# A change to a kernel

A Trainium2 kernel in Tile. Each change is traced through the code before it is run; then its result is given, and at the end why.

## The inputs

From the reference program:

~~~python
D_MODEL = 2048
BATCH = 1
SEQ = 256
DEPTH = 2
RMS_EPS = 1e-6
Q_BLOCK = 128
SSD_HEADS = 32
SSD_HEAD_DIM = 64
SSD_WIDTH = SSD_HEADS * SSD_HEAD_DIM
SSD_GROUPS = 4
SSD_STATE = 128
SSD_CONV = 4
SSD_CHUNK = 128
SSD_CONV_CH = SSD_WIDTH + 2 * SSD_GROUPS * SSD_STATE
MLA_HEADS = 16
MLA_Q_RANK = 512
MLA_KV_RANK = 512
MLA_NOPE = 128
MLA_ROPE = 64
MLA_V = 128
MLA_WIDTH = MLA_HEADS * MLA_V
ROPE_THETA = 10000.0
SB_HEADS = 16
SB_HEAD_DIM = 128
SB_WIDTH = SB_HEADS * SB_HEAD_DIM
FFN_HIDDEN = -(-(8 * D_MODEL) // (3 * 256)) * 256
IN_SPLITS = (SSD_WIDTH, SSD_CONV_CH, SSD_HEADS, MLA_Q_RANK, MLA_KV_RANK, MLA_ROPE)
IN_WIDTH = sum(IN_SPLITS)
IN_OFFSETS = tuple(int(v) for v in np.cumsum(IN_SPLITS)[:-1])
MIX_WIDTH = SSD_WIDTH + MLA_WIDTH
N_EVEN = (DEPTH + 1) // 2
N_ODD = DEPTH // 2
kernel_name = 'hybrid_ssd_mla_stickbreaking_block'
_drawn_inputs = setup_inputs
def setup_inputs(seed: int = 0) -> dict:
    key = jax.random.key(seed)
    ks = jax.random.split(key, 24)
    f32 = jnp.float32
    def dense(k, shape, fan_in):
        return jax.random.normal(k, shape, f32) * fan_in ** -0.5
    def gain(k, shape):
        return 1.0 + 0.02 * jax.random.normal(k, shape, f32)
    dt0 = jnp.exp(jax.random.uniform(ks[6], (N_EVEN, SSD_HEADS), f32, math.log(1e-3), math.log(1e-1)))
    return {
        'x': jax.random.normal(ks[0], (BATCH, SEQ, D_MODEL), f32),
        'mix_norm': gain(ks[1], (DEPTH, D_MODEL)),
        'ffn_norm': gain(ks[2], (DEPTH, D_MODEL)),
        'w_in': dense(ks[3], (N_EVEN, D_MODEL, IN_WIDTH), D_MODEL),
        'conv_w': dense(ks[4], (N_EVEN, SSD_CONV, SSD_CONV_CH), SSD_CONV),
        'conv_b': 0.02 * jax.random.normal(ks[5], (N_EVEN, SSD_CONV_CH), f32),
        'dt_bias': dt0 + jnp.log(-jnp.expm1(-dt0)),
        'a_log': jnp.log(jax.random.uniform(ks[7], (N_EVEN, SSD_HEADS), f32, 1.0, 16.0)),
        'd_skip': gain(ks[8], (N_EVEN, SSD_HEADS)),
        'ssd_norm': gain(ks[9], (N_EVEN, SSD_WIDTH)),
        'q_norm': gain(ks[10], (N_EVEN, MLA_Q_RANK)),
        'kv_norm': gain(ks[11], (N_EVEN, MLA_KV_RANK)),
        'w_uq': dense(ks[12], (N_EVEN, MLA_Q_RANK, MLA_HEADS * (MLA_NOPE + MLA_ROPE)), MLA_Q_RANK),
        'w_ukv': dense(ks[13], (N_EVEN, MLA_KV_RANK, MLA_HEADS * (MLA_NOPE + MLA_V)), MLA_KV_RANK),
        'w_out_even': dense(ks[14], (N_EVEN, MIX_WIDTH, D_MODEL), MIX_WIDTH),
        'w_qkv': dense(ks[15], (N_ODD, D_MODEL, 3 * SB_WIDTH), D_MODEL),
        'w_out_odd': dense(ks[16], (N_ODD, SB_WIDTH, D_MODEL), SB_WIDTH),
        'w_gate': dense(ks[17], (DEPTH, D_MODEL, FFN_HIDDEN), D_MODEL),
        'w_up': dense(ks[18], (DEPTH, D_MODEL, FFN_HIDDEN), D_MODEL),
        'w_down': dense(ks[19], (DEPTH, FFN_HIDDEN, D_MODEL), FFN_HIDDEN),
        'final_norm': gain(ks[20], (D_MODEL,)),
    }
def setup_inputs(seed=0):
    import zlib
    import numpy as np
    out = dict(_drawn_inputs(seed))
    spreads = {}
    factors = {'ffn_norm': 3.23,
     'conv_b': 2.815,
     'd_skip': 26.902,
     'ssd_norm': 17.462,
     'q_norm': 8.0,
     'kv_norm': 8.0,
     'final_norm': 8.228}
    for name, (base, spread) in spreads.items():
        noise = np.random.default_rng([zlib.crc32(name.encode()), seed]).standard_normal(out[name].shape)
        drawn = base * np.exp(spread * noise) if base else spread * noise
        out[name] = jnp.asarray(drawn.astype(out[name].dtype))
    for name, factor in factors.items():
        out[name] = (out[name] * factor).astype(out[name].dtype)
    return out
~~~

## The kernel

This version passes the check below. Parts that the changes do not touch are left out, as marked.

~~~python
from contextlib import ExitStack, contextmanager, nullcontext
import concourse.bass as bass
import concourse.tile as tile
from concourse import mybir
from concourse.masks import make_identity
from concourse._compat import with_exitstack
F32 = mybir.dt.float32
F32R = mybir.dt.float32r
BF16 = mybir.dt.bfloat16
AF = mybir.ActivationFunctionType
ALU = mybir.AluOpType
AX = mybir.AxisListType
P = 128
D = 2048
KD = D // P
S = 256
EPS = 1e-6
SSD_W = 2048
HID = 5632
HT = HID // P
OFF_Z, OFF_XBC, OFF_DT, OFF_CQ, OFF_CKV, OFF_KR = 0, 2048, 5120, 5152, 5664, 6176
NEG = -1.0e30
class Slot:
    def __init__(self, raw, part):
        self.raw, self.part, self.last, self.readers = raw, part, None, []
        self.left = self.time = 0
    def used(self, product, time):
        self.last, self.time = product.ins, time
        self.left -= 1
class Trunk:
    def __init__(self, ctx, tc, ins, out):
        self.tc, self.nc, self.i, self.out = tc, tc.nc, ins, out
        ec = ctx.enter_context
        self.cp = ec(tc.tile_pool(name="const", bufs=1))
        self.sp = ec(tc.tile_pool(name="small", bufs=2))
        self.dp = ec(tc.tile_pool(name="scratch", bufs=1, space=bass.MemoryType.DRAM))
        self.weight_slots()
        self.ap = ec(tc.tile_pool(name="acts", bufs=42))
        ps = bass.MemoryType.PSUM
        self.pacc = ec(tc.tile_pool(name="pacc", bufs=1, space=ps))
        self.ptr = ec(tc.tile_pool(name="ptr", bufs=4, space=ps))
        self.banks = ["acc0", "acc1", "acc2", "acc3"]
        self.n = self.parts = 0
        self.cast = None
        self.pressing = []
        self.now, self.clock, self.tasks = 0, 0, []
        self.wprio = 100000
        tc.cur_priority = 10000000
    @contextmanager
    def priority(self, at):
        keep, self.tc.cur_priority = self.tc.cur_priority, at
        yield
        self.tc.cur_priority = keep
    @contextmanager
    def urgent(self):
        traced = self.nc.cur_bb.bb.instructions
        keep, self.tc.cur_priority = self.tc.cur_priority, self.URGENT
        last = traced[-1]
        yield
        self.tc.cur_priority = keep
        n = next(k for k in reversed(range(len(traced))) if traced[k] is last) + 1
        self.pressing.extend((self.parts, ins) for ins in traced[n:]
                             if ins.engine in (mybir.EngineType.Activation, mybir.EngineType.DVE))
    def after_urgent(self):
        order = ExitStack()
        for part, ins in self.pressing:
            if part <= self.parts - len(self.slots["wh"]):
                order.enter_context(self.tc.issue_after(ins))
        self.pressing = [p for p in self.pressing if p[0] > self.parts - len(self.slots["wh"])]
        return order
    def spawn(self, gen, rank=None):
        t = {"gen": gen, "wake": self.now, "done": False, "rank": rank or self.tc.cur_priority}
        self.tasks.append(t)
        self.advance(t)
        return t
    def advance(self, t):
        try:
            with self.priority(t["rank"]):
                t["wake"] = self.now + next(t["gen"])
        except StopIteration:
            t["done"] = True
            self.tasks.remove(t)
    def join(self, t):
        while not t["done"]:
            self.advance(t)
    def tick(self):
        self.now += 1
        ready = [t for t in self.tasks if t["wake"] <= self.now]
        for t in ready[:2]:
            if not t["done"]:
                self.advance(t)
    HIGH, LOW, SUMS = 4, 6, 2
    def weight_slots(self):
        nc, n = self.nc, self.HIGH + self.LOW + self.SUMS
        base = -(-nc.sbuf_base // 256) * 256
        nc.alloc_sbuf_tensor("arena", [P, n * 2048 + 4096], F32, align_bytes=256)
        self.slots = {"wh": [], "w": [], "wsum": []}
        for k in range(n):
            tag = "wh" if k < self.HIGH else "w" if k < self.HIGH + self.LOW else "wsum"
            at = lambda name, shape, dt, o=0: nc.alloc_sbuf_tensor_at(name, shape, dt, offset=base + 8192 * k + o)
            part = at(f"{tag}{k}", [P, 4, 512], F32R).ap()
            raw = None if tag == "wh" else at(f"{tag}{k}", [P, 4, 512], F32).ap()
            self.slots[tag].append(Slot(raw, part))
        at = lambda name, shape, q=0: nc.alloc_sbuf_tensor_at(
            name, shape, F32, offset=base + 8192 * n + 2048 * q).ap()
        self.more_high = [self.slots["wh"].pop()]
        self.xres = at("xres", [P, 2, D])
        self.saved = [self.dp.tile([P, 2, 512], F32, name=f"saved{j}") for j in range(4)]
        self.lent = []
        for k in range(2):
            lent = lambda dt: nc.alloc_sbuf_tensor_at(
                f"lent{k}", [P, 4, 512], dt, offset=base + 8192 * (n + k)).ap()
            self.lent.append(Slot(lent(F32), lent(F32R)))
        self.spare = [at(f"spare{q}", [P, 512], q) for q in range(8)]
    def wsum(self):
        return self.wtile("wsum")
    def wtile(self, tag="w"):
        slot = min((s for s in self.slots[tag] if s.left == 0), key=lambda s: s.time)
        slot.readers, slot.left = [], -1
        return slot
    def filled(self, slot, *writers):
        if slot.last is not None:
            for ins in writers:
                self.tc.add_manual_dep(ins, slot.last.name, mybir.DependencyInfo(
                    mybir.DependencyClass.Sync, mybir.DependencyReason.DATA), reason="the low part's last product")
    def overwrite(self, slot, ins, kind=mybir.DependencyClass.NoSync):
        for r in slot.readers:
            self.tc.add_manual_dep(ins, r.name, mybir.DependencyInfo(
                kind, mybir.DependencyReason.DATA), reason="the tile's sums")
    def high(self):
        slot = self.slots["wh"].pop(0)
        self.slots["wh"].append(slot)
        return slot.part
    def nm(self, s):
        self.n += 1
        return f"{s}_{self.n}"
    def s2(self, shape, dt=F32):
        return self.ap.tile([P, *shape], dt, name=self.nm("s2"), tag="s2")
    def small(self, shape, tag, dt=F32, bufs=2):
        return self.sp.tile(shape, dt, name=self.nm(tag), tag=tag, bufs=bufs)
    def acc(self, shape):
        b = self.banks.pop(0)
        self.banks.append(b)
        return self.pacc.tile([P, *shape], F32, name=self.nm("acc"), tag=b, bufs=1)
    def tr(self, shape):
        return self.ptr.tile([P, *shape], F32, name=self.nm("tr"), tag="tr")
    def at(self, shape):
        return self.ptr.tile([P, *shape], F32, name=self.nm("at"), tag="tr")
    def constants(self):
        nc, i = self.nc, self.i
        c = lambda shape, name, dt=F32: self.cp.tile(shape, dt, name=name)
        c([P, 48], "filler")
        rows_m, rows_a, rows_b = self.s2([P])[:32], self.s2([P])[:56], self.s2([P])[:120]
        with self.priority(0):
            nc.sync.dma_start(rows_m, i["mix_norm"].rearrange("l (k p) -> (l k) p", p=P))
        for c in (0, 256):
            with self.priority(0):
                nc.sync.dma_start(self.xres[:, :, c:c + 256],
                                  i["x"][0, :, c:c + 256].rearrange("(t p) d -> p t d", p=P))
        for j in range(1, 4):
            with self.priority(self.wprio + 1000 * j - 500):
                nc.sync.dma_start(self.xres[:, :, j * 512:(j + 1) * 512],
                                  i["x"][0, :, j * 512:(j + 1) * 512].rearrange("(t p) d -> p t d", p=P))
        with self.priority(self.wprio + 3500):
            self.small_loads(rows_a, rows_b)
        with self.priority(self.wprio + 6500):
            self.wdt = []
            for q in range(4):
                w = self.s2([4, 96])
                rows = slice(q * 512, (q + 1) * 512)
                for c0, c1, off in ((0, 32, OFF_DT), (32, 96, OFF_KR)):
                    nc.sync.dma_start(w[:, :, c0:c1],
                                      i["w_in"][0, rows, off:off + c1 - c0].rearrange("(k p) n -> p k n", p=P))
                self.wdt.append(w)
        with self.priority(1):
            self.constant_tiles(rows_m, rows_a, rows_b)
    def small_loads(self, rows_a, rows_b):
        nc, i = self.nc, self.i
        c = lambda shape, name, dt=F32: self.cp.tile(shape, dt, name=name)
        for r0, r1, name in ((0, 32, "ffn_norm"), (32, 48, "ssd_norm"), (48, 52, "q_norm"), (52, 56, "kv_norm")):
            nc.gpsimd.dma_start(rows_a[r0:r1], i[name].rearrange("l (k p) -> (l k) p", p=P))
        nc.gpsimd.dma_start(rows_b[0:96], i["conv_w"].rearrange("e j (k p) -> (e j k) p", p=P))
        nc.gpsimd.dma_start(rows_b[96:120], i["conv_b"].rearrange("e (k p) -> (e k) p", p=P))
        self.hp = c([P, 3, 32], "hp")
        for r, name in enumerate(("dt_bias", "a_log", "d_skip")):
            nc.gpsimd.dma_start(self.hp[:, r, :], i[name][0:1, :].partition_broadcast(P))
        self.rope = c([P, 2, 2, 32], "rope")
        nc.gpsimd.dma_start(self.rope, i["rope"].rearrange("(t p) c d -> p t c d", p=P))
    def constant_tiles(self, rows_m, rows_a, rows_b):
        nc = self.nc
        c = lambda shape, name, dt=F32: self.cp.tile(shape, dt, name=name)
        self.ident = c([P, P], "ident")
        make_identity(nc, self.ident)
        warm = self.small([P, 1], "warm")
        nc.scalar.activation(warm, self.ident[:, 0:1], AF.Exp)
        self.ident_r = c([P, P], "ident_r", F32R)
        nc.gpsimd.dma_start(self.ident_r.bitcast(F32), self.ident)
        self.identb = c([P, P], "identb", BF16)
        make_identity(nc, self.identb)
        ones = self.s2([P])
        nc.gpsimd.memset(ones, 1.0)
        self.tri_u = c([P, P], "tri_u")
        nc.gpsimd.affine_select(self.tri_u, ones, [[1, P]], ALU.is_ge, 0.0, base=0, channel_multiplier=-1)
        tri_l = self.s2([P])
        nc.gpsimd.affine_select(tri_l, ones, [[-1, P]], ALU.is_ge, 0.0, base=0, channel_multiplier=1)
        self.tri_l, self.ones_r = c([P, P], "tri_l", F32R), c([P, P], "ones_r", F32R)
        nc.gpsimd.tensor_copy(self.tri_l, tri_l)
# ... lines 208 to 211 left out
        self.cmask = c([P, P], "cmask", BF16)
        nc.gpsimd.affine_select(self.cmask, zero, [[-1, P]], ALU.is_ge, NEG, base=0, channel_multiplier=1)
        self.vm, self.va, self.vb = c([P, 32], "vm"), c([P, 56], "va"), c([P, 120], "vb")
        self.g_mix = (self.vm[:, 0:16], self.vm[:, 16:32])
# ... lines 216 to 220 left out
    def vectors(self, rows, v):
        m = rows.shape[0]
        pt = self.tr([m])
        self.nc.tensor.transpose(pt, rows, self.ident[:m, :m])
        self.nc.vector.tensor_copy(v, pt)
    def rstd(self, ssq, n):
        nc = self.nc
        sh = [P, 2]
        v, y, r = self.small(sh, "rsv"), self.small(sh, "rsy"), self.small(sh, "rstd", bufs=8)
        nc.vector.tensor_scalar(v, ssq, 1.0 / n, EPS, op0=ALU.mult, op1=ALU.add)
        self.newton(v, y, r)
        return r
    def newton(self, v, y, r):
        nc = self.nc
        nc.scalar.activation(y, v, AF.Sqrt)
        nc.vector.reciprocal(y, y)
        if v.shape[1] == 1:
            nc.vector.scalar_tensor_tensor(r, y, v, y, op0=ALU.mult, op1=ALU.mult)
        else:
            nc.vector.tensor_tensor(r, y, y, op=ALU.mult)
            nc.vector.tensor_tensor(r, r, v, op=ALU.mult)
        nc.vector.tensor_scalar(r, r, -0.5, 1.5, op0=ALU.mult, op1=ALU.add)
        nc.vector.tensor_tensor(r, r, y, op=ALU.mult)
    def square_sum(self, src, col):
        junk = self.s2([512])
        self.nc.scalar.activation(junk[:, :src.shape[-1]], src, AF.Square, accum_out=col)
    def split(self, hi, lo, src, weight=False):
        nc = self.nc
        cast = nc.scalar.copy(hi, src).ins
        if weight:
            if self.cast is not None:
                self.tc.add_manual_dep(cast, self.cast.name, mybir.DependencyInfo(
                    mybir.DependencyClass.NoSync, mybir.DependencyReason.DATA), reason="weight tiles in order")
            self.cast = cast
        return nc.vector.tensor_tensor(lo, src, hi.bitcast(F32), op=ALU.subtract).ins
    def transpose(self, out, src):
        if src.dtype == F32R:
            self.nc.tensor.transpose(out.bitcast(F32R), src, self.ident_r)
        else:
            self.nc.tensor.transpose(out, src, self.ident)
    def transpose_split(self, src, res, g=None, wait=3, rank=None):
        for k2 in range(2):
            yield wait if k2 == 0 else 1
            pt = self.tr([2, S])
            for k in range(2):
                for t in range(2):
                    self.transpose(pt[:, k, t * P:(t + 1) * P], src(t, 2 * k2 + k))
            hi, lo = self.s2([2, S], F32R), self.s2([2, S], F32R)
            if g is None:
                with self.urgent() if rank == self.URGENT else self.priority(rank or self.tc.cur_priority):
                    self.split(hi, lo, pt)
            else:
                with self.urgent() if rank == self.URGENT else self.priority(rank or self.tc.cur_priority):
                    gk = [g[:, kk:kk + 1] for kk in (2 * k2, 2 * k2 + 1)]
                    for k in range(2):
                        act = self.nc.scalar.activation(hi[:, k], pt[:, k], AF.Copy, scale=gk[k])
                    for k in range(2):
                        dve = self.nc.vector.scalar_tensor_tensor(lo[:, k], pt[:, k], gk[k], hi[:, k].bitcast(F32),
                                                                  op0=ALU.mult, op1=ALU.subtract)
                self.lo = dve.ins
                if rank and rank >= 99000 and k2 == 0:
                    self.first = [act.ins, dve.ins]
            res.append((hi, lo))
    def transpose_plain(self, src, res, wait=4):
        for k2 in range(2):
            yield wait if k2 == 0 else 1
            pt = self.tr([2, S])
            for k in range(2):
                for t in range(2):
                    self.nc.tensor.transpose(pt[:, k, t * P:(t + 1) * P], src(t, 2 * k2 + k), self.ident)
            o = self.s2([2, S])
            self.nc.vector.tensor_copy(o, pt)
            res.append(o)
    def evac(self, ps, func=AF.Copy, scale=None):
        res = []
        for t in range(2):
            o = self.s2([512])
            with self.urgent():
                if scale is None:
                    self.nc.scalar.copy(o, ps[t])
                else:
                    self.nc.scalar.activation(o, ps[t], func, scale=scale[:, t:t + 1])
            res.append(o)
        return res
    def load_split(self, view, nk, n):
        nc = self.nc
        for k0 in range(0, nk, 4):
            k1 = min(nk, k0 + 4)
            res = []
            with self.priority(self.wprio):
                self.wprio += 1000
                slot = self.wtile()
                w, wl = slot.raw, slot.part
                self.filled(slot, *[nc.sync.dma_start(dst, src).ins for dst, src in view(w, k0, k1)])
                self.parts += 1
                order = self.after_urgent()
                for ins in self.first if self.wprio <= 105000 else ():
                    order.enter_context(self.tc.issue_after(ins))
                wh, slot.left = self.high(), 2 * (k1 - k0)
                step = 1 if self.wprio < 102000 else 2 if self.wprio < 106000 else k1 - k0
                for c in range(0, k1 - k0, step):
                    d = c + step
                    self.last_split = self.split(wh[:, c:d, :n], wl[:, c:d, :n], w[:, c:d, :n], True)
                for k in range(k0, k1):
                    res.append((wh[:, k - k0, :n], wl[:, k - k0, :n], slot))
                order.close()
            yield from res
    @staticmethod
    def cols(wd, c0, n=512, r0=0, first=False):
        def view(w, k0, k1):
            step = 2 if first and k0 == 0 else k1 - k0
            for k in range(k0, k1, step):
                yield (w[:, k - k0:k - k0 + step, :n],
                       wd[r0 + k * P:r0 + (k + step) * P, c0:c0 + n].rearrange("(k p) n -> p k n", p=P))
        return view
    def project(self, xT, view, nk, n=512, done=None, stagger=0):
        nc = self.nc
        ps = [self.acc([n]) for _ in range(2)]
        def unit(k, t, hi, lo, wh, wl, slot):
            ts = slice(t * P, (t + 1) * P)
            nc.tensor.matmul(ps[t], hi[:, ts], wh, start=k == 0, stop=False)
            self.clock += 1
            slot.used(nc.tensor.matmul(ps[t], hi[:, ts], wl, start=False, stop=False), self.clock)
            nc.tensor.matmul(ps[t], lo[:, ts], wh, start=False, stop=k == nk - 1)
        held = []
        for k, w in enumerate(self.load_split(view, nk, n)):
            ops = (*xT(k), *w)
            unit(k, 0, *ops)
            if k < nk - stagger:
                unit(k, 1, *ops)
            else:
                held.append((k, ops))
            self.tick()
        if done:
            done(0, ps[0])
        for k, ops in held:
            unit(k, 1, *ops)
        if done:
            done(1, ps[1])
        return ps
    def operand_tile(self, st, k, t):
        return tuple(o[:, t * P:(t + 1) * P] for o in self.pairs(st["xT"])(k))
    def pairs(self, blocks):
        def get(k):
            task, res = blocks[k // 4]
            self.join(task)
            hi, lo = res[k % 4 // 2]
            return hi[:, k % 2], lo[:, k % 2]
        return get
    def norm_block(self, st, j, g, wait=2, rank=None, blocks=False, spill=None, pause=2):
        x, res = self.xres, []
        def gen():
            yield from self.transpose_split(
                lambda t, k: x[:, t, j * 512 + k * P:j * 512 + (k + 1) * P], res, g[:, 4 * j:4 * j + 4], wait, rank)
            if j == 2:
                st["lo"] = self.lo
            for t in range(2):
                self.square_sum(x[:, t, j * 512:(j + 1) * 512], st["ssq"][:, t, j:j + 1])
            if spill is not None:
                self.nc.gpsimd.dma_start(spill[j], x[:, :, j * 512:(j + 1) * 512])
        st["xT"].append((self.spawn(gen()), res))
        if blocks and j == 1:
            self.make_sums(st, pause)
    def make_sums(self, st, pause):
        def gen():
            yield pause
            yield from self.operand_sums(st)
        st["late"] = self.spawn(gen())
    def operand_sums(self, st):
        sub = lambda o, p, q: self.nc.vector.tensor_tensor(o, p, q, op=ALU.subtract)
        add = lambda o, p, q: self.nc.vector.tensor_tensor(o, p, q, op=ALU.add)
        s1, s2, s3, s4 = ([self.s2([4, P])] * 2 for _ in range(4))
        at = lambda s, k: s[0][:, 2 * k:2 * k + 2]
        for task, _ in st["xT"][:2]:
            self.join(task)
        raw = {}
        for j in range(2):
            for k, (hi, lo) in enumerate(st["xT"][j][1]):
                raw[j, k] = self.s2([2, S])
                add(raw[j, k], hi.bitcast(F32), lo.bitcast(F32))
# ... lines 401 to 408 left out
        for n, a in ((5, s1), (6, s2), (7, s3), (3, s4)):
# ... lines 410 to 412 left out
            st["S"].append((hi, lo))
        st["plain"] = True
    def more_sums(self, st):
        sub = lambda o, p, q: self.nc.vector.tensor_tensor(o, p, q, op=ALU.subtract)
        add = lambda o, p, q: self.nc.vector.tensor_tensor(o, p, q, op=ALU.add)
        yield 40
        self.join(st["xT"][2][0])
        a = {}
        for j, (hi, lo) in enumerate(st["xT"][2][1]):
            r = self.s2([2, S])
            add(r, hi.bitcast(F32), lo.bitcast(F32))
            a.update({(t, j): r[:, :, t * P:(t + 1) * P] for t in range(2)})
        yield 1
        s12, s34 = self.s2([4, P]), self.s2([4, P])
        s1, s2, s3, s4 = s12[:, :2], s12[:, 2:], s34[:, :2], s34[:, 2:]
        add(s1, a[1, 0], a[1, 1])
        sub(s2, s1, a[0, 0])
        sub(s3, a[0, 0], a[1, 0])
        sub(s4, a[0, 1], s2)
        for s in (s12, s34):
            yield 1
            hi, lo = self.s2([4, P], F32R), self.s2([4, P], F32R)
            self.split(hi, lo, s)
            st["N"].append((hi, lo))
    def norm_operand(self, st, j, g):
        x = self.xres
        def squares():
            for t in range(2):
                self.square_sum(x[:, t, j * 512:(j + 1) * 512], st["ssq"][:, t, j:j + 1])
        self.operand_block(st, j, lambda t, k: x[:, t, j * 512 + k * P:j * 512 + (k + 1) * P],
                           g[:, 4 * j:4 * j + 4], squares, 9)
    def norm_begin(self):
        return {"ssq": self.small([P, 2, 4], "ssq"), **self.operand()}
    def norm_end(self, st, n=D):
        for task, _ in st["xT"]:
            self.join(task)
        s = self.small([P, 2], "ssqs")
        self.nc.vector.tensor_reduce(s, st["ssq"], AX.X, ALU.add)
        return self.rstd(s, n)
    def load_residual(self, src):
        for j in range(4):
            self.nc.gpsimd.dma_start(self.xres[:, :, j * 512:(j + 1) * 512], src(j))
    def add_tile(self, t, c, j, scale=None):
        nc, xs = self.nc, self.xres[:, t, j * 512:(j + 1) * 512]
        with self.urgent():
            if scale is None:
                nc.vector.tensor_tensor(xs, c, xs, op=ALU.add)
            else:
                nc.vector.scalar_tensor_tensor(xs, c, scale[:, t:t + 1], xs, op0=ALU.mult, op1=ALU.add)
    def add_residual(self, ps, j):
        for t in range(2):
            self.add_tile(t, ps[t], j)
    def project_residual(self, st, view, scale=None, done=None):
        nc, x = self.nc, self.xres
        def add(n):
            def take(t, c, s):
                if "residual" in st:
                    for task, _ in st["xT"]:
                        self.join(task)
                    self.join(st["residual"])
                nc.vector.tensor_tensor(s, c, s, op=ALU.add)
                self.add_tile(t, s, n, scale() if scale else None)
            return take
        for n in (0, 2):
            self.pair(st, view(n), view(n + 1), add(n), add(n + 1), self.HALF if n else self.LATE)
            if done:
                done(n)
                done(n + 1)
    URGENT = 50000
    def operand(self):
        return {"xT": [], "A": {}, "S": [], "N": []}
    def operand_block(self, st, j, src, g, then=None, wait=1):
        nc = self.nc
        def gen():
            res = []
            for t in range(2):
                yield 2 if t == 0 else 1
                pt = self.tr([4, P])
                for k in range(4):
                    nc.tensor.transpose(pt[:, k], src(t, k), self.ident)
                r = self.s2([4, P])
                with self.urgent():
                    nc.vector.tensor_tensor(r, pt, g.unsqueeze(2).to_broadcast([P, 4, P]),
                                            op=ALU.mult)
                res.append(r)
            if then:
                then()
            yield wait
            self.operand_ready(st, j, res, 1)
        st["xT"].append((self.spawn(gen()), None))
    def operand_ready(self, st, j, res, pace=0):
        nc = self.nc
        nc = self.nc
        st["A"][j] = res
        if len(st["A"]) < 2:
            return
        (a11, a21), (a12, a22) = st["A"][0], st["A"][1]
        sub = lambda o, p, q: nc.vector.tensor_tensor(o, p, q, op=ALU.subtract)
        def paced():
            if not pace:
                return nullcontext()
            return self.tc.issue_after(self.last_split)
        def gen():
            s1, s2, s4 = (self.s2([4, P]) for _ in range(3))
            with paced():
                nc.vector.tensor_tensor(s1, a21, a22, op=ALU.add)
                sub(s2, s1, a11)
            yield pace
            with paced():
                sub(a21, a11, a21)
                sub(s4, a12, s2)
            for n, a in enumerate((a11, a12, a22, s1, s2, a21, s4)):
                yield pace
                hi, lo = self.s2([4, P], F32R), self.s2([4, P], F32R)
                with paced():
                    self.split(hi, lo, a)
                st["S"].append((hi, lo))
        if pace:
            st["paced"] = self.spawn(gen())
        else:
            for _ in gen():
                pass
    def wload(self, view, k0):
        w = self.wtile()
        with self.priority(self.wprio):
            self.wprio += 100
            self.filled(w, *[self.nc.sync.dma_start(dst, src).ins for dst, src in view(w.raw, k0, k0 + 4)])
        return w
    def wsplit(self, w, uses, n=4, *kind):
        wh, wl = self.high()[:, :n], w.part[:, :n]
        self.parts += 1
        with self.priority(self.wprio), self.after_urgent():
            self.wprio += 100
            self.last_split = self.split(wh, wl, w.raw[:, :n], True)
        self.overwrite(w, self.last_split, *kind)
        w.left = uses
        return wh, wl, w
    def wsub(self, o, p, q, so=None, sp=None, sq=None, after=None):
        half = lambda w, n: w.raw if n is None else w.raw[:, 2 * n:2 * n + 2]
        with self.priority(self.wprio), self.tc.issue_after(after) if after else nullcontext():
            self.wprio += 100
            ins = self.nc.vector.tensor_tensor(half(o, so), half(p, sp), half(q, sq), op=ALU.subtract).ins
        for w in (p, q):
            w.readers.append(ins)
        if not o.readers:
            self.filled(o, ins)
    HALF = ("M1", "M5", "c0", "M3", "M6", "M2", "M4", "M7", "c2", "c1", "c3")
    MORE = ("M1", "M5", "c2", "t1", "t2", "t4", "n0", "n2", "n4", "M3", "M6", "M2", "t3", "M4", "n1", "M7", "n3", "c3")
    LATE = ("M1", "M5", "M3", "M6", "M2", "M7", "M4", "c0", "c1", "c2", "c3")
    def pair(self, st, va, vb, left, right, order=HALF, after=None):
        nc = self.nc
        raw = {}
        def load(*ms):
            for m in ms:
                v = (va, vb)[int(m[2]) - 1 if m[0] == "b" else int(m[1]) % 2]
                raw[m] = self.wload(v, 4 * int(m[1]) - 4 if m[0] == "b" else 8 + int(m[1]) // 2 * 4)
        load("b11", "b12", "b22")
        b11, b12, b22 = (raw[m] for m in ("b11", "b12", "b22"))
        src = {"M1": b11, "M3": b22, "M7": b12}
# ... lines 572 to 584 left out
        ps = {n: self.pacc.tile([P, 512], F32, name=self.nm("acc"), tag=b, bufs=1)
              for n, b in (("z", z), ("p3", p3), ("p2", p2), ("p4", p4))}
        todo = {"z": 7, "p3": 5, "p2": 3, "p4": 3} if more else {"z": 5, "p3": 4, "p2": 3, "p4": 3}
        started, kept = set(), {}
        def mm(b, x, y, stop=False):
            m = nc.tensor.matmul(ps[b], x, y, start=b not in started, stop=stop, skip_group_check=True)
            started.add(b)
            return m
        def add(b, x, w, keep=None):
# ... lines 594 to 619 left out
        def ops(m):
            if "plain" in st and m in ("M1", "M2", "M4"):
                return [self.operand_tile(st, k + 4 * (m != "M1"), m == "M4") for k in range(4)]
            return [tuple(o[:, k] for o in st["S"][place[m]]) for k in range(4)]
        keeps = [m for m in ("M1", "M5", "M6", "M7") if not more or m in ("M6", "M7")]
        def more_ops(m):
            if m in ("M1", "M2", "M4"):
                return [self.operand_tile(st, k + 8 + 2 * (m != "M1"), m == "M4") for k in range(2)]
            n = (5, 6, 7, 3).index(int(m[1]))
            return [tuple(o[:, n % 2 * 2 + k] for o in st["N"][n // 2]) for k in range(2)]
        def halves(w, *ms):
            wh, wl, slot = w
            for n, part in enumerate(ms):
                if part is None:
                    continue
                m, keep = part
                at = slice(2 * n, 2 * n + 2)
                add(bank[m], more_ops(m), (wh[:, at], wl[:, at], slot), keep and m)
# ... lines 638 to 692 left out
    def residual_back(self):
        for j in range(4):
            yield 12 if j == 0 else 6
            self.nc.gpsimd.dma_start(self.xres[:, :, j * 512:(j + 1) * 512], self.saved[j])
    def residual_away(self):
        for j in range(4):
            yield 4
            self.nc.gpsimd.dma_start(self.saved[j], self.xres[:, :, j * 512:(j + 1) * 512])
    def lend(self):
        for slot, tag in zip(self.lent, ("wsum", "w")):
            slot.time = self.clock
            self.slots[tag].append(slot)
    def ffn(self, layer, st, gain_next):
# ... lines 706 to 709 left out
        def left(t, c, s):
            nonlocal rstd
            if rstd is None:
                rstd = self.norm_end(st)
            nc.vector.tensor_tensor(s, c, s, op=ALU.add)
            nc.scalar.activation(s, s, AF.Silu, scale=rstd[:, t:t + 1])
            h[t] = s
        def right(t, c, s):
            nc.vector.tensor_tensor(s, c, s, op=ALU.add)
            nc.vector.scalar_tensor_tensor(h[t], s, rstd[:, t:t + 1], h[t], op0=ALU.mult, op1=ALU.mult)
            words = self.s2([512], F32R)
            nc.gpsimd.dma_start(words.bitcast(F32), h[t])
            h[t] = words
        def gate_up(n):
            self.pair(st, self.cols(wg, n * 512), self.cols(wu, n * 512), left, right,
                      self.MORE if n >= 3 else self.HALF, None if n else "lo")
            res = []
            return self.spawn(self.transpose_split(
                lambda t, k, h=tuple(h): h[t][:, k * P:(k + 1) * P], res, wait=10 if n < HID // 512 - 1 else 6, rank=self.URGENT)), res
        def down(act, n0, n):
            ps = self.project(self.pairs(act), self.cols(wd, n * 512, r0=n0 * 512), 4 * len(act))
            for t in range(2):
                with self.urgent():
                    s = self.s2([512])
                    nc.scalar.copy(s, ps[t])
                nc.gpsimd.dma_start(self.saved[n][:, t], s, accum_op=ALU.add)
# ... lines 736 to 758 left out
        return nst
    def final(self, n, aT, view, nk):
        nc, x = self.nc, self.xres
        if n == 0:
# ... lines 763 to 770 left out
        js = slice(n * 512, (n + 1) * 512)
        def done(t, ps):
            xs, sq = x[:, t, js], self.ssq[t]
            nc.vector.tensor_tensor(xs, ps, xs, op=ALU.add)
            self.square_sum(xs, sq[:, n:n + 1])
            o = self.s2([512])
            (nc.vector if n == 3 else nc.gpsimd).tensor_tensor(o, xs, self.fg[n], op=ALU.mult)
            self.xg[t].append(o)
            if n == 2:
                nc.vector.tensor_reduce(sq[:, 4:5], sq[:, 0:3], AX.X, ALU.add)
                nc.vector.tensor_scalar(sq[:, 4:5], sq[:, 4:5], 1.0 / D, EPS, op0=ALU.mult, op1=ALU.add)
            if n < 3:
                return
            v, y, r = (self.small([P, 1], "fin" + q) for q in "vyr")
            nc.vector.tensor_scalar(v, sq[:, 3:4], 1.0 / D, sq[:, 4:5], op0=ALU.mult, op1=ALU.add)
            self.newton(v, y, r)
            for j in range(4):
                xj = self.xg[t][j]
                if j < 2:
                    nc.vector.tensor_scalar(xj, xj, r, None, op0=ALU.mult)
                else:
                    nc.scalar.activation(xj, xj, AF.Copy, scale=r)
                (nc.sync if j < 2 else nc.scalar).dma_start(self.out[0, t * P:(t + 1) * P,
                                                                     j * 512:(j + 1) * 512], xj)
        self.project(aT, view, nk, done=done, stagger=8 if n == 3 else 0)
# ... lines 796 to 799 left out
        cols = lambda part, g: self.cols(wq, part * 2048 + g * 512)
# ... lines 801 to 822 left out
        st = self.norm_begin()
# ... lines 824 to 826 left out
    def norm_next(self, st, n, g):
        if n < 2:
            self.norm_operand(st, n, g)
        else:
            self.norm_block(st, n, g, 2 if n == 2 else 6, self.URGENT)
            if n == 2:
                st["more"] = self.spawn(self.more_sums(st))
    def out_tiles(self, g):
        if g < 2:
            return [self.s2([4, P]) for _ in range(2)]
        return [(self.s2([2, S], F32R), self.s2([2, S], F32R)) for _ in range(2)]
    def out_head(self, g, o, h, po):
        if g < 2:
            for t in range(2):
                self.nc.scalar.copy(o[t][:, h], po[:, t * P:(t + 1) * P])
        else:
            self.split(o[h // 2][0][:, h % 2], o[h // 2][1][:, h % 2], po)
# ... lines 844 to 857 left out
    def residual_late(self, st):
        while not all(t["done"] for t, _ in st["xT"]):
            yield 1
        self.load_residual(lambda j: self.saved[j])
    def operand_late(self, st, wait):
        yield wait
        for j in range(2):
            self.join(st["xT"][j][0])
        self.operand_ready(st, 1, st["A"][1], 1)
    def scaled(self, st, func=AF.Copy):
        nc = self.nc
        def to(res):
            def take(t, c, s):
                if "rstd" not in st:
                    st["rstd"] = self.norm_end(st)
                nc.vector.tensor_tensor(s, c, s, op=ALU.add)
                nc.scalar.activation(s, s, func, scale=st["rstd"][:, t:t + 1])
                res[t] = s
            return take
        return to
    def stick_weights(self, qk, res, half):
        nc = self.nc
        N = 3 * P
        yield 5
        for t, _ in qk:
# ... lines 883 to 903 left out
        def parted(e):
            eh, el = self.s2([N], F32R), self.s2([N], F32R)
            with self.urgent():
                self.split(eh, el, e)
            return eh, el
# ... lines 909 to 926 left out
        xT = self.pairs(st["xT"])
# ... lines 928 to 983 left out
        st = self.norm_begin()
# ... lines 985 to 987 left out
    def dt_and_krope(self, rstd, xT):
# ... lines 989 to 1007 left out
        pt = self.tr([2, 96])
# ... lines 1009 to 1014 left out
        v, e, d, s2, q = (self.s2([2, 32]) for _ in range(5))
# ... lines 1016 to 1021 left out
        nc.vector.tensor_tensor(s2, e, e, op=ALU.mult)
# ... lines 1023 to 1046 left out
        pt = self.tr([P])
# ... lines 1048 to 1050 left out
        self.acs_rows = self.dp.tile([64, P], F32, name="acs_rows")
# ... lines 1052 to 1116 left out
        pt = self.tr([4, P])
# ... lines 1118 to 1121 left out
    def ssd_group(self, g, conv, cconv, cb, xdt, y):
        nc = self.nc
        hs = slice(8 * g, 8 * g + 8)
        bc = lambda ap: ap.unsqueeze(2).to_broadcast([P, 8, 64])
        v3 = lambda ap: ap.rearrange("p (h d) -> p h d", d=64)
        yield 1
        self.join(cb)
# ... lines 1129 to 1146 left out
        self.join(conv[0])
        xT, cT = conv[1], cconv[1]
        yield 3 if g else 6
        for t in range(2):
            pt = self.tr([512])
            for k in range(4):
                nc.tensor.transpose(pt[:, k * P:(k + 1) * P], xT[k // 2][:, k % 2, t * P:(t + 1) * P], self.ident)
            nc.vector.tensor_tensor(v3(xdt[t]), v3(pt), bc(self.dt[:, t, hs]), op=ALU.mult)
            nc.vector.tensor_tensor(v3(y[t]), v3(pt), bc(self.hp[:, 2, hs]), op=ALU.mult)
            yield 1
        xd = self.s2([512])
        nc.gpsimd.tensor_tensor(v3(xd), v3(xdt[0]), bc(self.edec[:, 0, hs]), op=ALU.mult)
        yield 6
        pst = self.at([512])
        nc.tensor.matmul(pst, self.b0[:, g], xd, start=True, stop=True)
        st = self.s2([512])
        nc.scalar.copy(st, pst)
        for c in range(2):
            yield 2
            py = self.at([512])
            for h in range(8):
                ds = slice(h * 64, (h + 1) * 64)
                nc.tensor.matmul(py[:, ds], rows[c, h // 4][:, h % 4], xdt[c][:, ds], start=True, stop=True)
            nc.vector.tensor_tensor(y[c], y[c], py, op=ALU.add)
        yield 2
        po = self.at([512])
        nc.tensor.matmul(po, cT[g // 2][:, g % 2, P:S], st, start=True, stop=True)
        yo = self.s2([512])
        nc.vector.tensor_tensor(v3(yo), v3(po), bc(self.edec[:, 1, hs]), op=ALU.mult)
        nc.gpsimd.tensor_tensor(y[1], y[1], yo, op=ALU.add)
    def mla_group(self, g, cq, ckv, oT):
        nc, i = self.nc, self.i
        wuq = i["w_uq"][0].rearrange("(k p) (h c) -> p k h c", p=P, c=192)
        wkv = i["w_ukv"][0].rearrange("(k p) (h c) -> p k h c", p=P, c=256)
        h0 = 4 * g
        def heads(wd, c0, n):
            def view(w, k0, k1):
                for k in range(k0, k1):
                    yield (w[:, k - k0, :4 * n].rearrange("p (h c) -> p h c", c=n),
                           wd[:, k, h0:h0 + 4, c0:c0 + n])
            return view
        def to_T(ps):
            raw, res = self.evac(ps), []
            return self.spawn(self.transpose_plain(lambda t, k: raw[t][:, k * P:(k + 1) * P], res), self.URGENT), res
        qp = self.evac_rope(self.project(cq, heads(wuq, 128, 64), 4, 256))
        q = to_T(self.project(cq, heads(wuq, 0, 128), 4))
        k = to_T(self.project(ckv, heads(wkv, 0, 128), 4))
        v = self.evac(self.project(ckv, heads(wkv, 128, 128), 4))
        o, left = self.out_tiles(g), [0, 1, 2, 3]
        def done(h):
            left.remove(h)
            if g < 2 and not left:
                with self.priority(10000000):
                    self.operand_ready(oT, g, o, 1)
        tasks = [self.spawn(self.mla_head(h, qp, q, k, v, g, o, 2 + 4 * h, done), self.URGENT) for h in range(4)]
        oT["xT"].append((self.spawn(self.wait_all(tasks)), o))
    def wait_all(self, tasks):
        yield 1 << 30
        for t in tasks:
            self.join(t)
    def evac_rope(self, ps):
        nc = self.nc
        rp, res = self.s2([2, 4, 64]), []
        qp = self.s2([2, 4, 64])
        for t in range(2):
            nc.scalar.copy(qp[:, t], ps[t])
            self.apply_rope(rp[:, t], qp[:, t], t, 4)
        def gen():
            yield 7
            pt = self.tr([2, S])
            for h in range(2):
                for t in range(2):
                    nc.tensor.transpose(pt[:, h, t * P:(t + 1) * P],
                                        rp[:, t, 2 * h:2 * h + 2].rearrange("p a d -> p (a d)"), self.ident)
            o = self.s2([2, S])
            nc.vector.tensor_copy(o, pt)
            res.append(o)
        return self.spawn(gen(), self.URGENT), res
    def mla_head(self, h, qp, q, k, v, g, o, wait, done):
        nc = self.nc
        scale = 192 ** -0.5
        yield wait
        for t, _ in (qp, q, k):
            self.join(t)
        qpT, qT, kT = qp[1][0][:, h // 2], q[1][h // 2][:, h % 2], k[1][h // 2][:, h % 2]
        sc = self.at([3 * P])
        for q0, q1, c0, ks in ((0, P, 0, P), (P, S, P, S)):
            dst = sc[:, c0:c0 + ks]
            nc.tensor.matmul(dst, qT[:, q0:q1], kT[:, 0:ks], start=True, stop=False)
            nc.tensor.matmul(dst, qpT[:, q0:q1], self.kpeT[:, h % 2, 0:ks], start=False, stop=False)
            nc.tensor.matmul(dst[:, ks - P:ks], self.identb, self.cmask, start=False, stop=True)
        mx, sm = self.small([P, 2], "mx"), self.small([P, 2], "sm")
        p = self.s2([3 * P])
        regs = (slice(0, P), slice(P, 3 * P))
        for t in range(2):
            nc.vector.tensor_reduce(mx[:, t:t + 1], sc[:, regs[t]], AX.X, ALU.max)
        nc.vector.tensor_scalar(mx, mx, -scale, None, op0=ALU.mult)
        for t in range(2):
            nc.scalar.activation(p[:, regs[t]], sc[:, regs[t]], AF.Exp, scale=scale, bias=mx[:, t:t + 1],
                                 accum_out=sm[:, t:t + 1])
        nc.vector.reciprocal(sm, sm)
# ... lines 1248 to 1250 left out
        pt = self.tr([3 * P])
        for b in range(3):
            nc.tensor.transpose(pt[:, b * P:(b + 1) * P], p[:, b * P:(b + 1) * P], self.ident)
        pT = self.s2([3 * P])
        nc.scalar.copy(pT, pt)
        yield 4
        cs = slice(h * P, (h + 1) * P)
# ... lines 1258 to 1262 left out
    def run(self):
        nc, i = self.nc, self.i
        self.constants()
        st = self.norm_begin()
        for j in range(4):
            self.norm_block(st, j, self.g_mix[0], 0 if j == 0 else 4 * j - 3, 100000 + 1000 * j - 400)
        self.join(st["xT"][0][0])
        st = self.even(st)
        st = self.ffn(0, st, self.g_mix[1])
        st = self.stick(st)
        self.ffn(1, st, None)
@with_exitstack
def trunk_kernel(ctx, tc, ins, out):
    with tc.manual_schedule(engines={mybir.EngineType.PE}):
        Trunk(ctx, tc, ins, out).run()
_INS = ["x", "mix_norm", "ffn_norm", "w_in", "conv_w", "conv_b", "dt_bias", "a_log", "d_skip", "ssd_norm",
        "q_norm", "kv_norm", "w_uq", "w_ukv", "w_out_even", "w_qkv", "w_out_odd", "w_gate", "w_up", "w_down",
        "final_norm"]
def rope_table():
    import numpy as np
    half = 32
    inv = np.float32(10000.0) ** (-np.arange(half, dtype=np.float32) / np.float32(half))
    ang = np.arange(S, dtype=np.float32)[:, None] * inv[None, :].astype(np.float32)
    return np.ascontiguousarray(np.stack([np.cos(ang), np.sin(ang)], axis=1).astype(np.float32))
def kernel(**inputs):
# ... lines 1288 to 1292 left out
    for name in _INS + ["rope"]:
        a = rope_table() if name == "rope" else np.ascontiguousarray(inputs[name])
        arrays[f"in_{name}_dram"] = a
        args[name] = nc.dram_tensor(f"in_{name}_dram", a.shape, mybir.dt.from_np(a.dtype), kind="ExternalInput").ap()
    out = nc.dram_tensor("out_0_dram", (1, S, D), F32, kind="ExternalOutput").ap()
# ... lines 1298 to 1302 left out
~~~

## The check

Each version is built for the chip and then run in the instruction-level simulator with its race detector on. The run must end, and the outputs must be finite and agree with the reference within bounds. A version can fail by a data race, a semaphore race, a deadlock, NaN or inf, wrong values, a read of memory that it has not written, or a refusal by the build. The simulator fills memory that was never written with NaN and refuses most reads of bytes that still belong to an earlier tile. Tile gives a tile its slot at its first write; tiles of one tag take their slots in the order in which the code first writes them, while other ready work may be reordered; a deadlock over slots is found when the kernel is built.

## Change 1, to the kernel above

~~~diff
--- before.py
+++ after.py
@@ -119,10 +119,7 @@
         slot.readers, slot.left = [], -1
         return slot
     def filled(self, slot, *writers):
-        if slot.last is not None:
-            for ins in writers:
-                self.tc.add_manual_dep(ins, slot.last.name, mybir.DependencyInfo(
-                    mybir.DependencyClass.Sync, mybir.DependencyReason.DATA), reason="the low part's last product")
+        pass
     def overwrite(self, slot, ins, kind=mybir.DependencyClass.NoSync):
         for r in slot.readers:
             self.tc.add_manual_dep(ins, r.name, mybir.DependencyInfo(
~~~

### Trace

1. The diff has one hunk. The body of `filled(self, slot, *writers)` becomes `pass`. It used to add, for each writer, a Sync edge to `slot.last`, the last product that read the slot's low part. The buffers touched are the arena slots of tags "w" and "wsum" and the two lent slots. No shape, PSUM bank, pool tag or index changes.

2. What memory is it? `weight_slots` allocates "arena" with `alloc_sbuf_tensor`, then lays views over it with `alloc_sbuf_tensor_at(name, shape, dt, offset=base + 8192 * k + o)`. For a "w" slot two tensors are made at one offset: `part` as F32R and `raw` as F32, each [P, 4, 512], 4*512*4 = 8192 bytes per partition. So `raw` and `part` are separate tensor handles over the same bytes.

3. Who uses the bytes in `load_split`? `slot = self.wtile()`; `w, wl = slot.raw, slot.part`; the DMA writes `w` (raw); `split` has ScalarE copy raw into `wh`, then VectorE writes `lo` (part) from `src` (raw) minus hi; TensorE reads `wl` (part) in `slot.used(nc.tensor.matmul(ps[t], hi[:, ts], wl, ...), self.clock)`. The next DMA into the slot writes raw.

4. Does automatic tracking order the next DMA after the last matmul on part? Dependencies are followed by access history. If that history is per tensor, raw holds DMA write, ScalarE read, VectorE read; part holds VectorE write and TensorE reads. The new DMA on raw would then wait for the VectorE subtraction, which read raw, and not for the TensorE readers of part. The removed edge carried the reason "the low part's last product", which is exactly that missing pair. It stood as a Sync edge, a real wait. The sibling `overwrite` by default uses NoSync for a same-engine VectorE order, consistent with hand-made tracking across the two names.

5. Could the history be by address, closing step 4? The two handles of one slot share the name f"{tag}{k}", but each is its own `alloc_sbuf_tensor_at` call with its own dtype. The printed code adds hand edges both in `filled` and in `overwrite`, whose VectorE write of part follows VectorE reads of raw by `wsub`. Under address tracking those edges would be redundant. The design reads as handle tracking; this is an inference, not a stated rule.

6. Run the slots. "w" has LOW = 6 slots, k = 4 to 9 (HIGH = 4). Early, `wtile` picks `min(... s.left == 0 ..., key=time)`; the first six calls take fresh slots with `last` None, so the old code added nothing. Trip seven reuses the slot whose last product is oldest, after `left` reached 0 in tracing: all 8 products (2 * 4) were traced. Tracing is not execution: the DMA sits on `nc.sync`, an independent queue, so it can be scheduled ahead of products.

7. Is there an indirect wait? The seventh DMA must wait for readers of raw: the ScalarE copy and the VectorE subtraction for the slot's first tile. Those finish before the products run, since each product waits on the subtraction. So the earliest legal DMA start precedes the matmuls that read `wl`. The high part is limited by `self.high()` rotating three tiles after `self.more_high` pops one; a split into a reused `wh` waits for earlier products on that same `wh`. That bounds split k+3 by products of tile k, but the DMA itself has no wh operand. Six low slots, split up to three ahead: the DMA for tile 7 needs split 1 only, which nothing holds until product 1.

8. Does the SP queue's order help? DMAs 1 to 6 write fresh slots and wait on nothing of TensorE, so DMA 7 follows promptly. The Trainium skill's architecture page says engines run in parallel and synchronise only through semaphores, so nothing holds SP behind PE.

9. The `wsub` path: `if not o.readers: self.filled(o, ins)` has VectorE write `o.raw` of a "wsum" slot while earlier products may still read `o.part`. VectorE and TensorE again have no order between them. The lent slots behave alike.

10. What shows first? The DMA write of raw against the matmul read of part is an unordered pair on the same SBUF bytes, across engines. The race detector is on, and its finding does not depend on the values being damaged; wrong values would come only after. Removing edges adds no cycle, so no deadlock follows. Every byte read was written earlier, and the arena is one allocation, so no released pool tile is involved.

11. Weighing: the unordered reuse occurs at the seventh weight tile and can occur at later reuses. The one way to pass is address-based tracking across the aliased handles, which step 5 makes unlikely. The forecast is a data race between the weight load and the low-part products.

Verdict before the run: it fails with a data race (chance of passing: 6 in 100).

### Result

The version failed with a data race.

~~~text
RaceCondition: Single-core race (core 0)
WRITE(w4_70) without proper synchronization with prior op READ(w4_69) which is PE instruction #14, but this WRITE is only synchronized with PE instructions through #9. The current op is SDMA packets on HWDGE queue of SP (qSPDynamicHW) engines 0,1,2,3,4,5,6,7,8,9,10,11,12,13,14,15 (#21 on engine 0).
Prior Instruction I-232 :  PE Matmult out=[dt.float32@acc_31_217_set:[[512, 128], [1, 512]]] in=[dt.float32r@w4_69_set:[[2048, 128], [1, 512]], dt.float32r@s2_15_187_set+128:[[512, 128], [1, 128]]] start_tensor_calc=False stop_tensor_calc=False tile_size=(128, 128) tile_position=(0, 0) 
Current Instruction I-541 :  SP DMACopy wait:S[DVE_49]>=10 out=[dt.float32@w4_70_set:[[2048, 128], [512, 4], [1, 512]]] in=[dt.float32@in_w_in_dram_set+6394368:[[6240, 128], [798720, 4], [1, 512]]] queue=qSPDynamicHW mode=Copy oob_is_err=True cce_op=AluOpType.bypass single_packet=False ant_dge_precooked=True  update:S[DMAHW5_49]+=16
~~~

## Why change 1 failed

Another version passed the same check. Against the failing version (the hunks that bear on the fault; 9 others are left out):

~~~diff
--- before.py
+++ after.py
@@ -119,7 +137,10 @@
         slot.readers, slot.left = [], -1
         return slot
     def filled(self, slot, *writers):
-        pass
+        if slot.last is not None:
+            for ins in writers:
+                self.tc.add_manual_dep(ins, slot.last.name, mybir.DependencyInfo(
+                    mybir.DependencyClass.Sync, mybir.DependencyReason.DATA), reason="the low part's last product")
     def overwrite(self, slot, ins, kind=mybir.DependencyClass.NoSync):
         for r in slot.readers:
             self.tc.add_manual_dep(ins, r.name, mybir.DependencyInfo(
~~~

The message pairs a weight load with a product. Current is "SP DMACopy" I-541, which writes `w4_70`, the float32 name (`raw`). Prior is PE instruction #14, Matmult I-232, which reads `w4_69`, the float32r name (`part`). `weight_slots` places both [P, 4, 512] tensors at the same `offset=base + 8192 * k + o`, so they share 8192 bytes per partition.

The load carries one wait, `S[DVE_49]>=10`, most likely on the VectorE subtraction that read the slot's raw words. Through that wait it is ordered only behind PE through #9, while #14 still reads `wl`. In the passing kernel `filled` gave the load a Sync edge to `slot.last`, the last traced product on `part`; the change made the body `pass`. That Tile does not join the two names is shown by the message, together with the removed lines.

The other version puts those lines of `filled` back. That is a cure: the load then really waits for the last product.

A chip is exposed too. The architecture page has engines synchronise only through semaphores and calls unsynchronised access to the same memory a real hazard. A load that lands early would feed raw words of the next tile to a low-part product. Not run.

The trace in hindsight. Steps 2, 3, 4 and 7 decided it: two handles on one slot, and a load that waits for the subtraction but not for the readers of `part`.

Step 7's "The high part is limited by `self.high()` rotating three tiles after `self.more_high` pops one" and its "split k+3" follow from HIGH = 4 less one pop, and hold while that popped slot stays out.

One reason in step 7 is false as written: "each product waits on the subtraction". In `unit` the first matmul of each k reads `hi` and `wh`, which needs only the ScalarE copy; the subtraction's output is read by the `wl` matmul. The step's conclusion stands only in part: the first tile is split one k at a time, so a reader of `wl` comes after the subtraction of its own k, and nothing the load waits for covers that reader.

The result settles the doubt left as an inference in step 5: the two names are not tracked as one. It also confirms step 7's missing indirect wait, since the only wait printed, on DVE, orders the load behind PE only through #9, short of #14. Step 9's "wsum" path is not in the message; the restored `filled` covers it as well. Step 6's seventh-load count agrees with the slot printed: `w4` is the first of the six "w" slots (k = 4 to 9).

To carry over. When an edit removes a hand-made Sync edge in code that lays two tensor names over the same SBUF bytes, list the readers under the other name and check whether any remaining wait of the next writer covers the last of them.
